# A change to a kernel

A Trainium2 kernel in raw Bass. Each change is traced through the code before it is run; then its result is given, and at the end why.

## The inputs

From the reference program:

~~~python
D_MODEL = 1024
BATCH = 1
SEQ = 256
DEPTH = 2
N_MIXERS = 2
N_CONV_LAYERS = (DEPTH + 1) // 2
N_MLA_LAYERS = DEPTH // 2
N_DENSE_LAYERS = (DEPTH + 1) // 2
N_MOE_LAYERS = DEPTH // 2
CONV_WIDTH = 3
N_HEADS = 8
QK_NOPE_DIM = 128
QK_ROPE_DIM = 64
QK_HEAD_DIM = QK_NOPE_DIM + QK_ROPE_DIM
V_HEAD_DIM = 128
Q_LORA_RANK = 384
KV_LORA_RANK = 256
ROPE_THETA = 10000.0
Q_BLOCK = 128
D_FF_DENSE = 2816
N_EXPERTS = 8
TOP_K = 2
D_FF_EXPERT = 2048
EPS = 1e-6
DEPTH_2 = 1
CHUNK = 64
MEM_LEN = 256
FOX_HEADS = 8
FOX_HEAD_DIM = 64
FOX_WIDTH = FOX_HEADS * FOX_HEAD_DIM
POOL_WIDTH = D_MODEL - FOX_WIDTH
POOL_WINDOWS = (2, 4, 8, 16)
POOL_GROUPS = len(POOL_WINDOWS)
POOL_GROUP_DIM = POOL_WIDTH // POOL_GROUPS
IN_COLS = 3 * FOX_WIDTH + POOL_WIDTH + FOX_HEADS
MEM_HEADS = 4
MEM_HEAD_DIM = 128
MEM_WIDTH = MEM_HEADS * MEM_HEAD_DIM
D_FF = ((-(-8 * D_MODEL // 3) + 255) // 256) * 256
_drawn_inputs = setup_inputs
def setup_inputs(seed=0):
    out = dict(first_inputs(seed))
    for name, value in second_inputs(seed + 1).items():
        if name != "x":
            out[name + "_2"] = value
    return out
def setup_inputs(seed=0):
    import zlib
    import numpy as np
    out = dict(_drawn_inputs(seed))
    spreads = {}
    factors = {'mla_q_a_norm': 8.0,
     'mla_kv_a_norm': 6.504,
     'mla_q_norm': 8.0,
     'mla_k_norm': 7.701,
     'g_q_fox_2': 6.218,
     'g_k_fox_2': 8.0,
     'g_mem_q_2': 8.0,
     'g_mem_kv_2': 8.0,
     'g_q_mem_2': 8.0,
     'g_k_mem_2': 8.0,
     'g_ffn_2': 8.0}
    for name, (base, spread) in spreads.items():
        noise = np.random.default_rng([zlib.crc32(name.encode()), seed]).standard_normal(out[name].shape)
        drawn = base * np.exp(spread * noise) if base else spread * noise
        out[name] = __import__('jax').numpy.asarray(drawn.astype(out[name].dtype))
    for name, factor in factors.items():
        out[name] = (out[name] * factor).astype(out[name].dtype)
    return out
~~~

## The kernel

This version passes the check below. Parts that the changes do not touch are left out, as marked.

~~~python
from contextlib import ExitStack
import concourse.bass as bass
import numpy as np
from concourse import mybir
P = 128
F32 = mybir.dt.float32
F32R = mybir.dt.float32r
I32 = mybir.dt.int32
ALU = mybir.AluOpType
ACT = mybir.ActivationFunctionType
AX = mybir.AxisListType
D = 1024
KD = D // P
T = 2
S = T * P
HALF = 512
# ... lines 17 to 22 left out
AHEAD = 3
# ... lines 24 to 42 left out
C_IDENT, C_MASK, C_BEFORE, C_UPTO, C_ONES, C_IOTA, C_FREQ, C_TIE, C_SEL = np.cumsum(
    [0, P, 3 * P, P, P, P, P, ROPE // 2, E]).tolist()
C_END = C_SEL + FOX_HEADS * P
# ... lines 46 to 68 left out
GAINS = [
# ... lines 70 to 73 left out
N_GAINS = sum(n for _, n in GAINS)
def weight_stream(A):
    def rows(w, k0, kn, c0, n):
# ... lines 77 to 88 left out
    for half in range(2):
# ... lines 90 to 114 left out
        g, part, half = c // 4, c // 2 % 2, c % 2
# ... lines 116 to 121 left out
def build(nc, A, out, upto=None):
# ... lines 123 to 128 left out
    PARTS = ["conv", "ffn1", "mla", "moe", "fox", "mem", "ffn2"]
    parts = PARTS if upto is None else PARTS[:PARTS.index(upto) + 1]
    with ExitStack() as ctx:
        sems = {}
        def sem(name):
            if name not in sems:
                sems[name] = ctx.enter_context(nc.semaphore(name))
            return sems[name]
# ... lines 137 to 142 left out
        xT_hi = sb("xT_hi", [P, KD, S], F32R)
        xT_lo = sb("xT_lo", [P, KD, S], F32R)
        junk = sb("junk", [P, T, D], mybir.dt.bfloat16)
        const = sb("const", [P, C_END])
        gain = sb("gain", [P, N_GAINS])
        eps = sb("eps", [P, 1])
        sumsq = sb("sumsq", [P, T])
        root = sb("root", [P, T])
# ... lines 151 to 167 left out
        ident = const[:, C_IDENT:C_IDENT + P]
# ... lines 169 to 173 left out
        M = {}
# ... lines 175 to 179 left out
        region(gain_rows=[P, P], conv_c=[P, T, HALF], conv_v=[P, T, HALF], conv_b=[P, T, HALF],
               vT=[P, KD, S + 2], conv_t=[P, S], conv_y=[P, 4, S],
               yT_hi=([P, KD, S], F32R), yT_lo=([P, KD, S], F32R))
# ... lines 183 to 201 left out
        region(mem=[P, T, D])
# ... lines 203 to 215 left out
        bank = [ctx.enter_context(nc.psum_tensor(f"bank{i}", [P, HALF], F32)) for i in range(8)]
# ... lines 217 to 224 left out
        W1, W2 = Stream("w1", first), Stream("w2", last)
# ... lines 226 to 231 left out
        def split_high(i, e, stream):
# ... lines 233 to 236 left out
            nc.scalar.activation(w_hi[:, slot, :n], raw[:, slot, :n], ACT.Copy).then_inc(stream.high, 1)
# ... lines 238 to 242 left out
        norm_parts = ["conv", "ffn1", "mla", "moe", "fox", "memkv", "mem", "ffn2"]
        per_norm, ffns = {p: 1 for p in norm_parts}, {"ffn1": 1, "ffn2": 1}
        heads = {"mla": HEADS, "fox": FOX_HEADS, "mem": MEM_HEADS}
        gives = {"xT_turned": (4, per_norm), "xT_high": (4, per_norm), "xT_low": (4, per_norm),
                 "squares": (T, per_norm), "root": (1, per_norm), "rinv": (1, per_norm),
                 "silu_done": (len(FF_GROUPS), ffns), "act_done": (len(FF_GROUPS), ffns),
                 "act_turned": (KF // 2, ffns), "act_high": (KF // 2, ffns), "act_low": (KF // 2, ffns),
                 "x_updated": (4, {p: 1 for p in PARTS}),
                 "left_half_summed": (1, {p: int(p != "moe") for p in PARTS})}
        gives |= {n: (1, heads) for n in ("scores_in_psum", "scores_ready", "exps_done", "probs_ready", "pT_turned", "pT",
                                          "values_in_psum", "value_high", "value_low")}
        def before(part, signal):
            times, by = gives[signal]
            names = list(by)
            return times * sum(by[n] for n in names[:names.index(part)])
        class Splitter:
            def __init__(self, split, stream, end):
                self.split, self.stream, self.end, self.done = split, stream, end, 0
            def ahead(self, i):
                while self.done < min(i + AHEAD + 1, self.end):
                    self.split(self.done, 0, self.stream)
# ... lines 264 to 271 stand in the diff
            return gain[:, GAIN_AT[name] + k:GAIN_AT[name] + k + 1]
        def per_feature(c, n):
# ... lines 274 to 283 stand in the diff
                        load(MOE0 + c, e, W1, *expert_chunk(A, e, c))
                sp.wait_ge(sem("overflow_known"), 1)
                over = sp.value_load(overflow[0:1, 0:1], min_val=0, max_val=1)
                with sp.If(over > 0):
                    with sp.Fori(0, E) as e:
                        for c in range(EXPERT_CHUNKS):
                            load(MOE0 + E * EXPERT_CHUNKS + c, e, W1, *expert_chunk(A, e, c))
                for i, (_, view, k, n) in enumerate(last[:ENDS2]):
                    if i < RING:
                        last_one = MOE0 + E * EXPERT_CHUNKS - 1
                        last_one -= (last_one - i) % RING
                        sp.wait_ge(W1.low, last_one + 1 + over * (E * EXPERT_CHUNKS))
                    load(i, 0, W2, view, k, n)
            for half in range(2):
                sp.wait_ge(sem("x_updated"), before(parts[-1], "x_updated") + 2 * half + 2)
                cols = slice(half * HALF, (half + 1) * HALF)
                sp.dma_start(out[0, :, cols].rearrange("(t p) d -> p t d", p=P), x[:, :, cols])\
                    .then_inc(sem("stored"), 16)
            sp.wait_ge(sem("stored"), 32)
        @block.gpsimd
        def _(pool):
            def small(dst, src, name, scattered=False):
                pool.dma_start(dst, src, allow_slow_non_contiguous=scattered).then_inc(sem("loaded_" + name), 16)
# ... lines 307 to 310 left out
            small(forget_w[:, :, :], A["w_in_2"][0][:, 3 * FOX + HALF:].rearrange("(k p) h -> p k h", p=P), "forget")
            small(forget_b[:, :], A["b_forget_2"][0:1, :].partition_broadcast(P), "forget")
            if "moe" in parts:
                pool.wait_ge(sem("x_updated"), before("mla", "x_updated") + 4)
                small(M["moe_g"][:, :], A["norm_ffn"][1:2, :].partition_broadcast(P), "moe_g")
            if "fox" in parts:
                pool.wait_ge(sem("x_updated"), before("moe", "x_updated") + 4)
                pool.wait_ge(W2.high, 2)
                small(M["mem"][:, :, :], A["mem_2"][0].rearrange("(t p) d -> p t d", p=P), "mem")
# ... lines 320 to 323 left out
        def _(act):
            A_ = nc.scalar.activation
            at = GAIN_AT
            rows = M["gain_rows"]
            def load_rows(name, src, n):
                act.dma_start(rows[at[name]:at[name] + n, :], src).then_inc(sem("loaded_gains"), 16)
            def rows_of(v):
                return v.rearrange("(k p) -> k p", p=P)
            def load_pair(name, src):
# ... lines 333 to 339 stand in the diff
            load_rows("norm_ffn1", rows_of(A["norm_ffn"][1]), 8)
            load_rows("q_a", rows_of(A["mla_q_a_norm"][0]), 3)
            load_rows("kv_a", rows_of(A["mla_kv_a_norm"][0]), 2)
            load_rows("q_nope", A["mla_q_norm"][0:1, :NOPE], 1)
            load_rows("k_nope", A["mla_k_norm"][0:1, :NOPE], 1)
            load_rows("g_mix_2", rows_of(A["g_mix_2"][0]), 8)
            load_pair("g_q_fox", A["g_q_fox_2"])
            load_pair("g_k_fox", A["g_k_fox_2"])
            load_rows("pool_scale", rows_of(A["pool_scale_2"][0]), 4)
            load_rows("g_mem_q", rows_of(A["g_mem_q_2"][0]), 8)
            load_rows("g_mem_kv", rows_of(A["g_mem_kv_2"][0]), 8)
            load_rows("g_q_mem", A["g_q_mem_2"], 1)
            load_rows("g_k_mem", A["g_k_mem_2"], 1)
            load_rows("g_ffn_2", rows_of(A["g_ffn_2"][0]), 8)
            w1, w2 = Splitter(split_high, W1, ENDS1), Splitter(split_high, W2, ENDS2)
# ... lines 355 to 368 stand in the diff
                    ins = A_(junk[:, t, :], src[:, t, :], ACT.Square, accum_out=ss[:, t:t + 1])
                    ins.then_inc(sem("squares"), 1)
                act.wait_ge(sem("squares"), before(p, "squares") + T)
                A_(rt[:, :], ss[:, :], ACT.Sqrt, bias=eps[:, :], scale=1.0 / D).then_inc(sem("root"), 1)
            def ffn(p, w):
                first_chunk, hi = start_of[p + "_up"], M[p + "_hi"]
                norm(p, x, x_ready[p], GAIN_OF[p], xT_hi, sumsq, root)
                act.wait_ge(sem("rinv"), before(p, "rinv") + 1)
                turned = 0
                def act_high(group):
                    nonlocal turned
                    for j in range(FF_GROUPS[group][1] // S):
                        act.wait_ge(sem("act_turned"), before(p, "act_turned") + turned + 1)
                        b = 4 + 2 * (group % 2) + j
                        A_(hi[:, 2 * turned:2 * turned + 2, :].rearrange("p k s -> p (k s)"), bank[b][:, :],
                           ACT.Copy).then_inc(sem("act_high"), 1)
                        turned += 1
                i = first_chunk
                for group, (_, n) in enumerate(FF_GROUPS):
                    parts_of = KD // (CHUNK // n) if CHUNK // n < KD else 1
# ... lines 389 to 397 left out
                w.ahead(i - 1)
                act_high(len(FF_GROUPS) - 1)
                w.ahead(start_of[p + "_down"] + KF // 2 - 1)
            def attention(p, n_heads, blocks, scale, turn, value_part, filler=None):
# ... lines 402 to 411 left out
                def copy_turned(h):
# ... lines 413 to 415 left out
                    A_(pT[:, h % 2, :], bank[7][:, :width], ACT.Copy).then_inc(sem("pT"), 1)
                def value_high(h):
                    act.wait_ge(sem("values_in_psum"), before(p, "values_in_psum") + h + 1)
                    dst, src = value_part(h, xT_hi)
                    A_(dst, src, ACT.Copy).then_inc(sem("value_high"), 1)
                def filled(h):
                    if filler:
                        filler(h)
                for i in range(-2, n_heads + 1):
                    for stage, h in ((turn, i + 2), (copy_turned, i), (value_high, i - 1), (filled, i), (exps, i + 1)):
# ... lines 426 to 441 stand in the diff
                for t in range(T):
                    ins = A_(buf[:, t, :], bank[2 * (q % 2) + t][:, :], ACT.Copy, scale=rinv[:, t:t + 1])
                ins.then_inc(sem(name), 1)
            def conv_v_turned(half):
                for j in range(2):
                    act.wait_ge(sem("conv_v_turned"), 2 * half + j + 1)
                    k = 4 * half + 2 * j
                    A_(M["vT"][:, k:k + 2, 2:], bank[4 + j][:, :].rearrange("p (k s) -> p k s", k=2),
                       ACT.Copy).then_inc(sem("conv_vT"), 1)
            def conv_high(half):
                act.wait_ge(sem("conv_y_done"), 4 * half + 4)
                A_(M["yT_hi"][:, 4 * half:4 * half + 4, :], M["conv_y"][:, :, :], ACT.Copy)\
# ... lines 454 to 459 left out
            w1.ahead(9)
# ... lines 461 to 465 left out
            w1.ahead(start_of["conv_out"] + 3)
            if "ffn1" in parts:
                ffn("ffn1", w1)
            if "mla" in parts:
                dn, q, kv, tmp = M["dn"], M["q"], M["kv"], M["tmp"]
                norm("mla", x, x_ready["mla"], GAIN_OF["mla"], xT_hi, sumsq, root)
                act.wait_ge(sem("rinv"), before("mla", "rinv") + 1)
                i, n = start_of["mla_down"], DOWN_COLS // 2
                for j in range(2):
                    used(w1, i + 2 * j + 1)
                    for t in range(T):
                        ins = A_(dn[:, t, j * n:(j + 1) * n], bank[2 * j + t][:, :n], ACT.Copy,
# ... lines 478 to 532 left out
                def turn(h):
# ... lines 534 to 537 left out
                    A_(M["qkT"][:, h % 2, S:], bank[4][:, S:], ACT.Copy, scale=g("k_nope")).then_inc(sem("mla_qkT"), 1)
# ... lines 539 to 543 left out
            if "moe" in parts:
                h_, rt, rc = M["h"], M["rt"], M["rc"]
                act.wait_ge(sem("loaded_router"), 16)
                A_(router_hi[:, :, :], router[:, :, :], ACT.Copy).then_inc(sem("router_high"), 1)
# ... lines 548 to 553 left out
                def job_high(job, e, dst):
                    act.wait_ge(sem("moe_job"), PROLOGUE_JOBS + job + 1 + JOBS * e)
                    A_(dst, bank[6 + job % 2][:, :], ACT.Copy).then_inc(sem("moe_job_high"), 1)
# ... lines 557 to 564 left out
                def expert(e, more):
                    for c in range(EXPERT_CHUNKS):
                        if c + AHEAD < EXPERT_CHUNKS or more:
                            split_high(MOE0 + c + AHEAD, e, W1)
# ... lines 569 to 578 left out
                    for half in range(2):
                        ins = A_(M["y"][:, half * HALF:(half + 1) * HALF], bank[4 + half][:, :], ACT.Copy)
                    ins.then_inc(sem("moe_y"), 1)
                A_(M["y"][:, :], const[:, :D], ACT.Copy, scale=0.0).then_inc(sem("moe_y"), 1)
# ... lines 583 to 589 left out
                with act.If(over > 0):
                    for c in range(AHEAD):
                        split_high(MOE0 + c, E, W1)
                    with act.Fori(E, 2 * E - 1) as e:
                        expert(e, True)
# ... lines 595 to 603 stand in the diff
                for j in range(2):
                    used(w2, 2 * j + 1)
                    for t in range(T):
                        ins = A_(z[:, t, j * HALF:(j + 1) * HALF], bank[2 * j + t][:, :], ACT.Copy,
# ... lines 608 to 614 stand in the diff
                        .then_inc(sem("fox_head_squares"), 1)
                act.wait_ge(sem("fox_sums"), T)
                A_(M["f_root"][:, :, :], M["f_ss"][:, :, :], ACT.Sqrt, bias=eps[:, :], scale=1.0 / FOX_DIM)\
# ... lines 618 to 622 left out
                w2.ahead(start_of["mem_kv"] - 3)
                for k in range(FOX_HEADS // 2):
                    act.wait_ge(sem("fox_pair_turned"), k + 1)
                    A_(M["fqT"][:, k, :], bank[4 + k % 2][:, :S], ACT.Copy, scale=g("g_q_fox"))
                    A_(M["fkT"][:, k, :], bank[4 + k % 2][:, S:], ACT.Copy, scale=g("g_k_fox"))\
                        .then_inc(sem("fox_qkT"), 1)
                w2.ahead(start_of["mem_kv"] - 1)
                def fox_value(h, o):
                    rows_ = slice(FOX_DIM * (h % 2), FOX_DIM * (h % 2 + 1))
                    return o[rows_, h // 2, :], bank[h // 2 % 2][rows_, :S]
                def beside(h):
                    if 1 <= h <= len(WINDOWS):
                        act.wait_ge(sem("pool_mapped"), h)
                        A_(xT_hi[:, KD // 2 + h - 1, :], bank[5][:, :S], ACT.Copy, scale=g("pool_scale", h - 1))\
                            .then_inc(sem("pool_high"), 1)
                    if h < len(WINDOWS):
# ... lines 639 to 641 left out
                        A_(M["mixed"][:, :], bank[4][:, :S], ACT.Copy).then_inc(sem("pool_mixed_copied"), 1)
                    if h in SPLIT_BESIDE:
                        w2.ahead(start_of["mem_kv"] + SPLIT_BESIDE.index(h))
                    if h == 5:
                        act.wait_ge(W2.used, start_of["mem_kv"] + 2)
                        for t in range(T):
                            ins = A_(M["mkv"][:, t, :MEM], bank[2 + t][:, :], ACT.Copy, scale=M["m_rinv"][:, t:t + 1])
                        ins.then_inc(sem("mem_k_done"), 1)
                attention("fox", FOX_HEADS, [(0, P), (P, 3 * P)], FOX_DIM ** -0.5, lambda h: None, fox_value, beside)
                w2.ahead(start_of["fox_out"])
                def memory_squares(j, src):
                    A_(M["mem_tmp"][:, :T * MEM].rearrange("p (t n) -> p t n", t=T), src, ACT.Square)\
# ... lines 654 to 657 left out
                def turned_pairs(dst, gname, signal, name):
                    for k in range(MEM_HEADS // 2):
                        act.wait_ge(sem(signal), k + 1)
                        A_(dst[:, 2 * k:2 * k + 2, :], bank[4 + k][:, :].rearrange("p (h s) -> p h s", h=2), ACT.Copy,
                           scale=g(gname)).then_inc(sem(name), 1)
                act.wait_ge(sem("mem_k_done"), 1)
                act.wait_ge(sem("value_low"), before("fox", "value_low") + FOX_HEADS)
# ... lines 665 to 668 left out
            if "mem" in parts:
                mq = M["mq"]
                norm("mem", x, x_ready["mem"], GAIN_OF["mem"], xT_hi, sumsq, root)
                act.wait_ge(sem("rinv"), before("mem", "rinv") + 1)
                used(w2, start_of["mem_q"] + 1)
                for t in range(T):
                    ins = A_(mq[:, t, :], bank[t][:, :], ACT.Copy, scale=rinv[:, t:t + 1])
# ... lines 676 to 679 left out
                attention("mem", MEM_HEADS, [(0, S), (S, 2 * S)], MEM_DIM ** -0.5, lambda h: None,
                          lambda h, o: (o[:, h, :], bank[h % 2][:, :S]))
                w2.ahead(start_of["mem_out"] + 1)
            if "ffn2" in parts:
                ffn("ffn2", w2)
        @block.vector
        def _(dve):
# ... lines 687 to 693 left out
            w1, w2 = Splitter(split_low, W1, ENDS1), Splitter(split_low, W2, ENDS2)
            def used(w, i):
                w.ahead(i)
                dve.wait_ge(w.stream.used, i + 1)
            def norm_low(p, gname, lo, hi):
                for b in range(4):
                    dve.wait_ge(sem("xT_high"), before(p, "xT_high") + b + 1)
                    for j in range(2):
                        k = 2 * b + j
                        ins = V.scalar_tensor_tensor(lo[:, k, :], bank[4 + b][:, j * S:(j + 1) * S], g(gname, k),
                                                     hi[:, k, :].bitcast(F32), ALU.mult, ALU.subtract)
                    ins.then_inc(sem("xT_low"), 1)
            def inverse(of, name, n, out_, in_):
# ... lines 707 to 714 stand in the diff
                for half in range(2):
                    if half == 0:
                        dve.wait_ge(sem("left_half_summed"), before(p, "left_half_summed") + 1)
                    else:
                        dve.wait_ge(w.stream.used, last_chunk + 1)
                    for t in range(T):
                        xs = x[:, t, half * HALF:(half + 1) * HALF]
                        V.tensor_tensor(xs, xs, bank[2 * t + half][:, :], ALU.add).then_inc(sem("x_updated"), 1)
                dve.wait_ge(sem("x_updated"), before(p, "x_updated") + 4)
            def ffn(p, w):
                act_, lo, hi = M[p + "_act"], M[p + "_lo"], M[p + "_hi"]
                norm(p)
                turned = 0
                def act_low(group):
                    nonlocal turned
                    for j in range(FF_GROUPS[group][1] // S):
                        dve.wait_ge(sem("act_high"), before(p, "act_high") + turned + 1)
                        b = 4 + 2 * (group % 2) + j
                        pair = slice(2 * turned, 2 * turned + 2)
                        V.tensor_tensor(lo[:, pair, :].rearrange("p k s -> p (k s)"), bank[b][:, :],
                                        hi[:, pair, :].bitcast(F32).rearrange("p k s -> p (k s)"),
# ... lines 736 to 738 left out
                for group, (_, n) in enumerate(FF_GROUPS):
                    parts_of = KD // (CHUNK // n) if CHUNK // n < KD else 1
                    i += 2 * parts_of
                    if group:
                        w.ahead(i - parts_of - 1)
# ... lines 744 to 750 left out
                w.ahead(i - 1)
                act_low(len(FF_GROUPS) - 1)
                residual(p, w, start_of[p + "_down"] + KF // 2 - 1)
            def attention(p, n_heads, blocks, scale, turn, add_bias, value_part, filler=None):
# ... lines 755 to 772 left out
                def value_low(h):
                    dve.wait_ge(sem("value_high"), before(p, "value_high") + h + 1)
                    lo_, src = value_part(h, xT_lo)
                    hi_, _ = value_part(h, xT_hi)
                    V.tensor_tensor(lo_, src, hi_.bitcast(F32), ALU.subtract).then_inc(sem("value_low"), 1)
# ... lines 778 to 782 left out
                                     (filled, i)):
                        if 0 <= h < n_heads:
                            stage(h)
# ... lines 786 to 791 stand in the diff
            freq = const[:, C_FREQ:C_FREQ + ROPE // 2]
            for t in range(T):
                ins = V.tensor_scalar(angle[:, 0, t, :], freq, pos_f[:, t:t + 1], None, ALU.mult)
# ... lines 795 to 803 left out
                link(V.scalar_tensor_tensor(a0, turns[:, :, :], -c, a0, ALU.mult, ALU.add))
            link(V.tensor_scalar(a1, a0, float(np.pi / 2), None, ALU.add))
            link(V.tensor_scalar(turns[:, :, :], a1, float(np.pi), -two_pi, ALU.is_gt, ALU.mult))
# ... lines 807 to 815 stand in the diff
                if half:
                    dve.wait_ge(sem("conv_v_turned"), 2)
                for t in range(T):
# ... lines 819 to 821 left out
            def conv_taps(half):
                if half:
                    dve.wait_ge(sem("conv_y_high"), 1)
                for k in range(4 * half, 4 * half + 4):
# ... lines 826 to 829 left out
                    for tap in (1, 2):
                        link(V.scalar_tensor_tensor(t1, vT[:, k, tap:tap + S], g("conv_w", KD * tap + k), t1,
# ... lines 832 to 837 left out
                part = slice(4 * half, 4 * half + 4)
# ... lines 839 to 841 left out
            w1.ahead(8)
            conv_taps(0)
            conv_v(1)
            w1.ahead(11)
            conv_taps(1)
            residual("conv", w1, start_of["conv_out"] + 3)
            if "ffn1" in parts:
                ffn("ffn1", w1)
            if "mla" in parts:
                dn, q, kv, tmp, rp = M["dn"], M["q"], M["kv"], M["tmp"], M["rope"]
                norm("mla")
                w1.ahead(start_of["mla_down"] + 3)
# ... lines 854 to 934 left out
            if "moe" in parts:
                rt, rc, slot_of, gate_of = M["rt"], M["rc"], M["slot_of"], M["gate_of"]
# ... lines 937 to 1000 left out
                def job_low(job, n_high, e, lo, hi):
                    src = bank[6 + job % 2]
# ... lines 1003 to 1057 left out
                w1.ahead(MOE0)
# ... lines 1059 to 1068 left out
                with dve.If(over > 0):
                    for c in range(AHEAD):
# ... lines 1071 to 1074 left out
                for n, (t, half) in enumerate(((0, 0), (1, 0), (0, 1), (1, 1))):
                    dve.wait_ge(sem("moe_last_scatter"), n + 1)
                    xs = x[:, t, half * HALF:(half + 1) * HALF]
                    V.tensor_tensor(xs, xs, bank[4 + n][:, :], ALU.add).then_inc(sem("x_updated"), 1)
# ... lines 1079 to 1086 stand in the diff
                w2.ahead(1)
                norm_low("memkv", "g_mem_kv", M["memT_lo"], M["memT_hi"])
                inverse("root", "rinv", before("memkv", "rinv") + 1, M["m_rinv"][:, :], M["m_root"][:, :])
                dve.wait_ge(sem("forget_product"), 1)
                V.tensor_copy(M["cT"][:, :], bank[7][:FOX_HEADS, :S]).then_inc(sem("forget_cT"), 1)
                w2.ahead(3)
# ... lines 1093 to 1112 left out
                def fox_group(j):
                    used(w2, 2 * j + 1)
                    for t in range(T):
                        ins = V.tensor_scalar(z[:, t, j * HALF:(j + 1) * HALF], bank[2 * (j % 2) + t][:, :],
# ... lines 1117 to 1177 left out
        def _(pe):
            mm, turn_ = nc.tensor.matmul, nc.tensor.transpose
# ... lines 1180 to 1187 left out
            def tall(w, i, e, xh, xl, k0, kn, n, banks, start, stop, tokens=T, turned_for=None):
                wh, wl = weights(w, i, e)
                for k in range(kn):
                    if turned_for and k % 2 == 0:
                        pe.wait_ge(sem("xT_low"), before(turned_for, "xT_low") + (k0 + k) // 2 + 1)
                    for t in range(tokens):
                        tok = slice(t * P, (t + 1) * P)
# ... lines 1195 to 1198 left out
            def wide(w, i, e, xh, xl, k0, banks, start, stop, tokens=T, halves_signal=None):
                wh, wl = weights(w, i, e)
                for half in range(2):
                    for k in range(2):
                        for t in range(tokens):
                            tok = slice(t * P, (t + 1) * P)
                            cols = slice(k * D + half * HALF, k * D + (half + 1) * HALF)
                            ins = three(bank[banks[2 * t + half]][:, :], xh[:, k0 + k, tok], xl[:, k0 + k, tok],
                                        wh[:, cols], wl[:, cols], start and k == 0, stop and k == 1)
# ... lines 1208 to 1210 left out
            def group(w, i, xh, xl, n, banks, turned_for=None, between=None):
                step = CHUNK // n if CHUNK // n < KD else KD
                for j in range(KD // step):
                    tall(w, i + j, 0, xh, xl, j * step, step, n, banks, j == 0, (j + 1) * step == KD,
                         turned_for=turned_for)
                    if between and j == 0:
                        between()
            def wide_all(w, name, xh, xl, kn, ready):
                for c in range(kn // 2):
                    ready(c)
                    last_one = c == kn // 2 - 1
                    wide(w, start_of[name] + c, 0, xh, xl, 2 * c, (0, 1, 2, 3), c == 0, last_one,
                         halves_signal="left_half_summed" if last_one else None)
# ... lines 1224 to 1230 stand in the diff
                            ins = turn_(bank[4 + b][:, at_:at_ + P], src[:, t, k * P:(k + 1) * P], ident)
                    ins.then_inc(sem("xT_turned"), 1)
            def ffn(p, w):
                norm(p, x, x_ready[p])
                i, turned = start_of[p + "_up"], 0
                def turn_group(gr):
# ... lines 1237 to 1239 left out
                    for j in range(n // S):
                        if gr >= 2:
                            pe.wait_ge(sem("act_low"), before(p, "act_low") + 2 * (gr - 2) + j + 1)
                        for k in range(2):
                            for t in range(T):
                                c0 = (2 * j + k) * P
                                ins = turn_(bank[4 + 2 * (gr % 2) + j][:, (k * T + t) * P:(k * T + t + 1) * P],
                                            M[p + "_act"][:, t, c0:c0 + P], ident)
                        ins.then_inc(sem("act_turned"), 1)
                        turned += 1
                for gr, (_, n) in enumerate(FF_GROUPS):
                    parts_of = KD // (CHUNK // n) if CHUNK // n < KD else 1
                    if gr:
                        pe.wait_ge(sem("silu_done"), before(p, "silu_done") + gr)
                    group(w, i, xT_hi, xT_lo, n, (0, 1), p)
# ... lines 1255 to 1257 left out
                    group(w, i + parts_of, xT_hi, xT_lo, n, (2, 3))
# ... lines 1259 to 1262 left out
            def attention(p, n_heads, blocks, turn, score, value, filler=None):
                def probabilities(h):
# ... lines 1265 to 1267 left out
                    for at_, (a, b) in enumerate(blocks):
                        ins = turn_(bank[7][:, at_ * P:(at_ + 1) * P], M[p + "_p"][:, h % 2, a:b], ident)
# ... lines 1270 to 1278 left out
                    if filler:
                        filler(h)
                for i in range(-2, n_heads + 1):
# ... lines 1282 to 1291 stand in the diff
                        for t in range(T):
                            c0 = (2 * j + k) * P
                            ins = turn_(bank[first_bank + j][:, (k * T + t) * P:(k * T + t + 1) * P],
                                        buf[:, t, c0:c0 + P], ident)
                    ins.then_inc(sem(name), 1)
            norm("conv", x, x_ready["conv"])
            pe.wait_ge(sem("gains_ready"), 1)
            bank_free = [None, None, ("conv_c_done", 1), ("conv_v_done", 1), ("conv_b_done", 1), ("conv_c_done", 2)]
            for q_ in range(6):
                if bank_free[q_]:
# ... lines 1302 to 1307 stand in the diff
                if q_ == 3:
                    pe.wait_ge(sem("conv_b_done"), 1)
                    turn_half(M["conv_b"], 6, "conv_b_turned")
# ... lines 1311 to 1316 left out
            wide_all(W1, "conv_out", M["yT_hi"], M["yT_lo"], KD,
# ... lines 1318 to 1320 left out
            if "mla" in parts:
                dn, q, kv = M["dn"], M["q"], M["kv"]
                norm("mla", x, x_ready["mla"])
                n = DOWN_COLS // 2
                for j in range(2):
                    for c in range(2):
                        tall(W1, start_of["mla_down"] + 2 * j + c, 0, xT_hi, xT_lo, 4 * c, 4, n, (2 * j, 2 * j + 1),
                             c == 0, c == 1, turned_for="mla")
                pe.wait_ge(sem("mla_dn"), 2)
                for b in range(3):
                    for k in range(2 * b, min(2 * b + 2, KQ + KKV)):
                        for t in range(T):
                            ins = turn_(bank[4 + b][:, ((k % 2) * T + t) * P:((k % 2) * T + t + 1) * P],
                                        dn[:, t, k * P:(k + 1) * P], ident)
# ... lines 1335 to 1337 left out
                for c in range(2):
                    wh, wl = weights(W1, start_of["mla_ukv"] + c, 0)
                    for s in range(2):
                        if c:
                            pe.wait_ge(sem("mla_kv_done"), s + 1)
                        for k in range(KKV):
                            cols = slice(k * D + s * HALF, k * D + (s + 1) * HALF)
# ... lines 1345 to 1386 left out
                wide_all(W1, "mla_o", xT_hi, xT_lo, KD, lambda c: pe.wait_ge(sem("value_low"), before("mla", "value_low") + HEADS))
# ... lines 1388 to 1497 left out
            if "fox" in parts:
                z, cs = M["z"], M["cs"]
                norm("fox", x, x_ready["fox"])
                free = [None, None, ("fox_qk_done", 1), ("fox_qk_done", 2)]
                def fox_group(j, between=None):
                    if free[j]:
                        pe.wait_ge(sem(free[j][0]), free[j][1])
# ... lines 1505 to 1511 stand in the diff
                    for k in range(KD):
                        ins = three(bank[7][:FOX_HEADS, :S], forget_hi[:, k, :], forget_lo[:, k, :], xT_hi[:, k, :],
                                    xT_lo[:, k, :], k == 0, k == KD - 1)
# ... lines 1515 to 1517 left out
                for t in range(T):
                    ins = turn_(bank[7][:, S + t * FOX_HEADS:S + (t + 1) * FOX_HEADS], M["cT"][:, t * P:(t + 1) * P],
                                ident[:FOX_HEADS, :FOX_HEADS])
# ... lines 1521 to 1523 left out
                for k in range(FOX_HEADS // 2):
                    if k >= 2:
                        pe.wait_ge(sem("fox_qkT"), k - 1)
                    for j in range(2):
                        for t in range(T):
                            c0 = j * FOX + k * P
                            ins = turn_(bank[4 + k % 2][:, (j * T + t) * P:(j * T + t + 1) * P], z[:, t, c0:c0 + P], ident)
# ... lines 1531 to 1539 left out
                for t in range(T):
                    ins = turn_(b[:FOX_HEADS, t * P:(t + 1) * P], cs[:, 0, t, :], ident)
# ... lines 1542 to 1587 left out
                def value(h):
                    if h >= 4:
                        pe.wait_ge(sem("value_low"), before("fox", "value_low") + h - 3)
# ... lines 1591 to 1595 left out
                attention("fox", FOX_HEADS, CAUSAL, lambda h: None, score, value, beside)
                memory_product(7)
                def turn_memory(src, name):
                    for k in range(MEM_HEADS // 2):
                        for h in range(2):
                            for t in range(T):
                                ins = turn_(bank[4 + k][:, (h * T + t) * P:(h * T + t + 1) * P],
                                            src[:, t, (2 * k + h) * P:(2 * k + h + 1) * P], ident)
                        ins.then_inc(sem(name), 1)
                def before_out(c):
                    pe.wait_ge(sem("value_low"), before("fox", "value_low") + FOX_HEADS)
# ... lines 1607 to 1610 left out
                wide_all(W2, "fox_out", xT_hi, xT_lo, KD, before_out)
            if "mem" in parts:
                mkv, mq = M["mkv"], M["mq"]
                pe.wait_ge(sem("mem_kT"), MEM_HEADS // 2)
                norm("mem", x, x_ready["mem"])
                group(W2, start_of["mem_q"], xT_hi, xT_lo, HALF, (0, 1), "mem")
# ... lines 1617 to 1624 left out
                def value_m(h):
                    if h >= 2:
                        pe.wait_ge(sem("value_low"), before("mem", "value_low") + h - 1)
                    pT = M["mem_pT"][:, h % 2, :]
                    for m in range(T):
                        ins = mm(bank[h % 2][:, :S], mkv[:, m, MEM + h * P:MEM + (h + 1) * P], pT[:, m * S:(m + 1) * S],
                                 start=(m == 0), stop=(m == T - 1))
                    ins.then_inc(sem("values_in_psum"), 1)
                attention("mem", MEM_HEADS, [(0, P), (S, S + P), (P, S), (S + P, 2 * S)], lambda h: None, score_m, value_m)
# ... lines 1634 to 1640 stand in the diff
    return arrays | {"shape_const": const, "shape_bands": bands}
def kernel(**inputs):
    import concourse.bacc as bacc
# ... lines 1644 to 1646 left out
    A = {n[3:]: nc.dram_tensor(n, a.shape, mybir.dt.from_np(a.dtype), kind="ExternalInput").ap()
         for n, a in arrays.items()}
    out = nc.dram_tensor("out_0", (1, S, D), F32, kind="ExternalOutput").ap()
    build(nc, A, out)
    return run_bass_kernel_spmd(nc, [arrays], core_ids=[0]).results[0]["out_0"]
~~~

## The check

Each version is built for the chip and then run in the instruction-level simulator with its race detector on. The run must end, and the outputs must be finite and agree with the reference within bounds. A version can fail by a data race, a semaphore race, a deadlock, NaN or inf, wrong values, a read of memory that it has not written, or a refusal by the build. The simulator fills memory that was never written with NaN and refuses most reads of bytes that still belong to an earlier tile. The race detector takes semaphore waits and drains, with what follows from them, as order. Queue order serves between TensorE's matmuls and transposes, except in the row-tile case below; on another engine it does not order a compute instruction's write after an earlier compute instruction's read, whatever the distance. It also counts as data races, when nothing orders them, two engines on one PSUM bank and 32-partition quadrant, reads included; two matmuls from different row tiles of one tiling mode into one bank and quadrant; and two Pool instructions in which different Q7 cores both read or both write the same 16 partitions, the cores being counted from each operand's start partition. A wait on an engine's compute instruction covers its earlier compute instructions. Most reads of SBUF or PSUM bytes last written under another tensor's name are refused, padding included.

## Change 1, to the kernel above

~~~diff
--- before.py
+++ after.py
@@ -264,8 +264,9 @@
                     self.done += 1
         ENDS1 = MOE0 + AHEAD if "moe" in parts else min(MOE0, start_of.get({"conv": "ffn1_up", "ffn1": "mla_down"}.get(parts[-1], ""), MOE0))
         ENDS2 = {"moe": 0, "fox": start_of["mem_q"], "mem": start_of["ffn2_up"]}.get(parts[-1], len(last))
-        x_ready = {"conv": ("loaded_x", 16, 16)} | {
-            p: ("x_updated", before(p, "x_updated") - 2, before(p, "x_updated")) for p in PARTS[1:]}
+        x_ready = {"conv": (("loaded_x_left", 16), ("loaded_x_right", 16))} | {
+            p: (("x_updated", before(p, "x_updated") - 2), ("x_updated", before(p, "x_updated"))) for p in PARTS[1:]}
+        mem_ready = (("loaded_mem", 16), ("loaded_mem", 16))
         GAIN_OF = {"conv": "norm_mix0", "ffn1": "norm_ffn0", "mla": "norm_mix1", "moe": "norm_ffn1", "fox": "g_mix_2",
                    "mem": "g_mem_q", "ffn2": "g_ffn_2"}
         def g(name, k=0):
@@ -274,10 +275,15 @@
             return c.unsqueeze(len(c.shape)).broadcast_to(list(c.shape) + [n])
         @block.sync
         def _(sp):
-            sp.dma_start(x[:, :, :], A["x"][0].rearrange("(t p) d -> p t d", p=P)).then_inc(sem("loaded_x"), 16)
-            sp.dma_start(const[:, :], A["shape_const"]).then_inc(sem("loaded_const"), 16)
+            sp.dma_start(ident, A["shape_const"][:, :P]).then_inc(sem("loaded_ident"), 16)
+            for half in range(2):
+                cols = slice(half * HALF, (half + 1) * HALF)
+                sp.dma_start(x[:, :, cols], A["x"][0][:, cols].rearrange("(t p) d -> p t d", p=P))\
+                    .then_inc(sem(("loaded_x_left", "loaded_x_right")[half]), 16)
             for i, (_, view, k, n) in enumerate(first[:min(ENDS1, MOE0)]):
                 load(i, 0, W1, view, k, n)
+                if i == 1:
+                    sp.dma_start(const[:, P:], A["shape_const"][:, P:]).then_inc(sem("loaded_const"), 16)
             if "moe" in parts:
                 with sp.Fori(0, E) as e:
                     for c in range(EXPERT_CHUNKS):
@@ -333,7 +339,7 @@
                 for half in (0, 1):
                     act.dma_start(rows[at[name]:at[name] + 1, half * FOX_DIM:(half + 1) * FOX_DIM],
                                   src).then_inc(sem("loaded_gains"), 16)
-            load_rows("norm_mix0", rows_of(A["norm_mix"][0]), 8)
+            act.dma_start(rows[:KD, :], rows_of(A["norm_mix"][0])).then_inc(sem("loaded_first_gain"), 16)
             load_rows("norm_ffn0", rows_of(A["norm_ffn"][0]), 8)
             load_rows("conv_w", A["conv_w"][0].rearrange("w (k p) -> (w k) p", p=P), 24)
             load_rows("norm_mix1", rows_of(A["norm_mix"][1]), 8)
@@ -355,14 +361,16 @@
             def used(w, i):
                 w.ahead(i)
                 act.wait_ge(w.stream.used, i + 1)
-            def norm(p, src, ready, gname, hi, ss, rt, n=D):
+            def norm(p, src, ready, gname, hi, ss, rt, between=None):
                 for b in range(4):
                     act.wait_ge(sem("xT_turned"), before(p, "xT_turned") + b + 1)
                     for j in range(2):
                         k = 2 * b + j
                         ins = A_(hi[:, k, :], bank[4 + b][:, j * S:(j + 1) * S], ACT.Copy, scale=g(gname, k))
                     ins.then_inc(sem("xT_high"), 1)
-                act.wait_ge(sem(ready[0]), ready[2])
+                if between:
+                    between()
+                act.wait_ge(sem(ready[1][0]), ready[1][1])
                 mean_square(p, src, ss, rt)
             def mean_square(p, src, ss, rt):
                 for t in range(T):
@@ -426,16 +434,20 @@
                         if 0 <= h < n_heads:
                             stage(h)
             act.wait_ge(sem("gains_turned"), 1)
-            A_(gain[:, :], bank[0][:, :N_GAINS], ACT.Copy).then_inc(sem("gains_ready"), 1)
+            A_(gain[:, :KD], bank[0][:, :KD], ACT.Copy).then_inc(sem("gains_ready"), 1)
+            act.wait_ge(sem("gains_ready"), 1)
+            w1.ahead(-AHEAD)
+            norm("conv", x, x_ready["conv"], GAIN_OF["conv"], xT_hi, sumsq, root, lambda: w1.ahead(1 - AHEAD))
+            w1.ahead(0)
+            act.wait_ge(sem("gains_turned"), 2)
+            A_(gain[:, KD:], bank[7][:, KD:N_GAINS], ACT.Copy).then_inc(sem("gains_ready"), 1)
             act.wait_ge(sem("angles"), 1)
-            act.wait_ge(sem("gains_ready"), 1)
             for j in range(2):
                 A_(cos2[:, :, j, :], angle[:, 1, :, :], ACT.Sin)
             A_(sin[:, :, :], angle[:, 0, :, :], ACT.Sin).then_inc(sem("rope_tables"), 1)
             act.wait_ge(sem("rope_tables"), 1)
             A_(nsin[:, :, :], sin[:, :, :], ACT.Copy, scale=-1.0).then_inc(sem("rope_tables"), 1)
-            w1.ahead(0)
-            norm("conv", x, x_ready["conv"], GAIN_OF["conv"], xT_hi, sumsq, root)
+            act.wait_ge(sem("gains_ready"), 2)
             act.wait_ge(sem("rinv"), before("conv", "rinv") + 1)
             def conv_gate(q, buf, name):
                 used(w1, 2 * q + 1)
@@ -595,9 +607,9 @@
                     expert(2 * E - 1, False)
             if "fox" in parts:
                 act.wait_ge(W1.used, MOE0 + E * EXPERT_CHUNKS + over * (E * EXPERT_CHUNKS))
-                w2.ahead(0)
+                w2.ahead(-AHEAD)
                 z, cs = M["z"], M["cs"]
-                norm("fox", x, x_ready["fox"], GAIN_OF["fox"], xT_hi, sumsq, root)
+                norm("fox", x, x_ready["fox"], GAIN_OF["fox"], xT_hi, sumsq, root, lambda: w2.ahead(1 - AHEAD))
                 act.wait_ge(sem("loaded_forget"), 32)
                 A_(forget_hi[:, :, :], forget_w[:, :, :], ACT.Copy).then_inc(sem("forget_high"), 1)
                 act.wait_ge(sem("rinv"), before("fox", "rinv") + 1)
@@ -608,7 +620,7 @@
                                  scale=rinv[:, t:t + 1])
                     ins.then_inc(sem("fox_qk_done"), 1)
                     if j == 0:
-                        norm("memkv", M["mem"], ("loaded_mem", 16, 16), "g_mem_kv", M["memT_hi"], M["m_ss"], M["m_root"])
+                        norm("memkv", M["mem"], mem_ready, "g_mem_kv", M["memT_hi"], M["m_ss"], M["m_root"])
                 act.wait_ge(sem("fox_qk_done"), 2)
                 for t in range(T):
                     A_(M["fox_tmp"][:, t * 2 * FOX:(t + 1) * 2 * FOX], z[:, t, :2 * FOX], ACT.Square)\
@@ -707,8 +719,10 @@
                 dve.wait_ge(sem(of), n)
                 V.reciprocal(out_, in_).then_inc(sem(name), 1)
                 dve.wait_ge(sem(name), n)
-            def norm(p):
+            def norm(p, between=None):
                 norm_low(p, GAIN_OF[p], xT_lo, xT_hi)
+                if between:
+                    between()
                 inverse("root", "rinv", before(p, "rinv") + 1, rinv[:, :], root[:, :])
             def residual(p, w, last_chunk):
                 w.ahead(last_chunk)
@@ -786,6 +800,10 @@
             V.memset(eps[:, :], EPS).then_inc(sem("zeroed"), 1)
             V.memset(M["vT"][:, :, 0:2], 0.0).then_inc(sem("zeroed"), 1)
             dve.wait_ge(sem("zeroed"), 2)
+            dve.wait_ge(sem("gains_ready"), 1)
+            w1.ahead(-AHEAD)
+            norm("conv", lambda: w1.ahead(1 - AHEAD))
+            w1.ahead(0)
             dve.wait_ge(sem("loaded_rope"), 48)
             dve.wait_ge(sem("loaded_const"), 16)
             link(V.tensor_copy(pos_f[:, :], pos_i[:, :]))
@@ -807,9 +825,7 @@
             link(V.tensor_tensor(a1, a1, turns[:, :, :], ALU.add))
             V.tensor_scalar(angle[:, :, :, :], angle[:, :, :, :], 3.1415925, -3.1415925, ALU.min, ALU.max)\
                 .then_inc(sem("angles"), 1)
-            dve.wait_ge(sem("gains_ready"), 1)
-            w1.ahead(0)
-            norm("conv")
+            dve.wait_ge(sem("gains_ready"), 2)
             def conv_v(half):
                 used(w1, 6 * half + 3)
                 dve.wait_ge(sem("conv_c_done"), half + 1)
@@ -1079,8 +1095,8 @@
                 dve.wait_ge(sem("x_updated"), before("moe", "x_updated") + 4)
             if "fox" in parts:
                 z, cs = M["z"], M["cs"]
-                w2.ahead(0)
-                norm("fox")
+                w2.ahead(-AHEAD)
+                norm("fox", lambda: w2.ahead(1 - AHEAD))
                 dve.wait_ge(sem("forget_high"), 1)
                 V.tensor_tensor(forget_lo[:, :, :], forget_w[:, :, :], forget_hi[:, :, :].bitcast(F32), ALU.subtract)\
                     .then_inc(sem("forget_low"), 1)
@@ -1224,7 +1240,7 @@
             def norm(p, src, ready):
                 for b in range(4):
                     if b in (0, 2):
-                        pe.wait_ge(sem(ready[0]), ready[1 + b // 2])
+                        pe.wait_ge(sem(ready[b // 2][0]), ready[b // 2][1])
                     for k in (2 * b, 2 * b + 1):
                         for t in range(T):
                             at_ = ((k % 2) * T + t) * P
@@ -1282,10 +1298,9 @@
                     for stage, h in ((turn, i + 2), (scores, i + 1), (filled, i), (values, i - 1), (probabilities, i)):
                         if 0 <= h < n_heads:
                             stage(h)
-            pe.wait_ge(sem("loaded_const"), 16)
-            pe.wait_ge(sem("loaded_gains"), 16 * N_GAIN_LOADS)
-            turn_(bank[0][:, :N_GAINS], M["gain_rows"][:N_GAINS, :], ident[:N_GAINS, :N_GAINS])\
-                .then_inc(sem("gains_turned"), 1)
+            pe.wait_ge(sem("loaded_ident"), 16)
+            pe.wait_ge(sem("loaded_first_gain"), 16)
+            turn_(bank[0][:, :KD], M["gain_rows"][:KD, :], ident[:KD, :KD]).then_inc(sem("gains_turned"), 1)
             def turn_half(buf, first_bank, name):
                 for j in range(2):
                     for k in range(2):
@@ -1302,6 +1317,10 @@
                     pe.wait_ge(sem(bank_free[q_][0]), bank_free[q_][1])
                 pair = (2 * (q_ % 2), 2 * (q_ % 2) + 1)
                 group(W1, 2 * q_, xT_hi, xT_lo, HALF, pair, "conv" if q_ == 0 else None)
+                if q_ == 0:
+                    pe.wait_ge(sem("loaded_gains"), 16 * N_GAIN_LOADS)
+                    turn_(bank[7][:, :N_GAINS], M["gain_rows"][:N_GAINS, :], ident[:N_GAINS, :N_GAINS])\
+                        .then_inc(sem("gains_turned"), 1)
                 if q_ == 2:
                     pe.wait_ge(sem("conv_v_done"), 1)
                     turn_half(M["conv_v"], 4, "conv_v_turned")
@@ -1505,7 +1524,7 @@
                     group(W2, 2 * j, xT_hi, xT_lo, HALF, (2 * (j % 2), 2 * (j % 2) + 1), "fox" if j == 0 else None,
                           between)
                 fox_group(0)
-                norm("memkv", M["mem"], ("loaded_mem", 16, 16))
+                norm("memkv", M["mem"], mem_ready)
                 def forget_product():
                     pe.wait_ge(sem("xT_low"), before("memkv", "xT_low") + 4)
                     pe.wait_ge(sem("forget_low"), 1)
@@ -1634,7 +1653,7 @@
                 wide_all(W2, "mem_out", xT_hi, xT_lo, MEM // P, lambda c: pe.wait_ge(sem("value_low"), before("mem", "value_low") + MEM_HEADS))
             if "ffn2" in parts:
                 ffn("ffn2", W2)
-N_GAIN_LOADS = len(GAINS) + 2
+N_GAIN_LOADS = len(GAINS) - 1 + 2
 def layout(inputs):
     const, bands = shape_constants()
     arrays = {n: np.ascontiguousarray(a) for n, a in inputs.items()}
~~~

### Trace

1. Hunks, in order.
- `x_ready` becomes a pair of (semaphore, value) pairs, and `mem_ready` is added.
- Sync: loads `ident`, then the halves of `x`, on three semaphores. The rest of `const` loads after weight chunk 1.
- ACT loads: the first gain goes into `rows[:KD]` on `loaded_first_gain`.
- ACT `norm` gains `between`, and its ready wait is `ready[1]`.
- ACT main line: `gain[:, :KD]` from bank 0, then split 0, the conv norm with split 1 inside, splits 2 and 3, `gain[:, KD:]` from bank 7, then the angle work. The conv norm moves above `act.wait_ge(sem("angles"), 1)`.
- ACT fox: `w2.ahead(-AHEAD)`, with `between` in the norm. Memkv uses `mem_ready`.
- DVE `norm` gains `between`. The conv norm moves above the angle work, and `gains_ready` 2 is awaited after it. Fox is changed likewise.
- PE `norm` indexes the pairs. The first turn is 8 rows into bank 0; the full turn goes into bank 7 after group 0. Memkv uses `mem_ready`.
- `N_GAIN_LOADS` drops by one.

2. Ready values. PE waits `ready[b // 2]` at b = 0 and b = 2. At b = 0, k = 0..3 reads columns 0..511 of `x`, which is the left load; at b = 2 it reads the right half. For later parts the values are `before - 2` and `before`, the same numbers as the old indices 1 and 2. Memkv is 16 both times. This closes.

3. Constants. PE reads `ident` after `loaded_ident`. The other columns are written under `loaded_const`, which DVE awaits before `freq`. PE no longer waits on `loaded_const` directly. Does a later PE use of the remaining columns have an order? ACT awaits `angles`, which follows DVE's wait, and then gives the conv signals. PE awaits `conv_c_done` at q_ = 2, so the chain exists if that signal is ACT's `conv_gate`; its calls are left out. The two DMA writes touch disjoint columns.

4. Gain loads. The printed ACT calls left on `loaded_gains` are `load_rows` for norm_ffn0, conv_w, norm_mix1, norm_ffn1, q_a, kv_a, q_nope, k_nope, g_mix_2, pool_scale, g_mem_q, g_mem_kv, g_q_mem, g_k_mem and g_ffn_2, which is 15, plus two pairs of 2. That gives 19 increments. With 18 names in `GAINS`, 18 - 1 + 2 = 19. The list itself is left out, as is whether norm_mix0 sits at row 0; the call order agrees with that. Rows sum to 103, within 128 partitions. No missing count is found.

5. Bank 0. PE turns 8 rows into `bank[0][:, :KD]`. ACT copies it after `gains_turned` 1 and gives `gains_ready` 1. PE keeps `pe.wait_ge(sem("gains_ready"), 1)` before group 0 writes banks 0 and 1. This closes.

6. Bank 7. The conv norm's block b = 3 lies there, read by ACT (`xT_high` 4) and DVE (`xT_low` 4). Group 0 with `turned_for="conv"` awaits `(k0 + k) // 2 + 1`, which reaches 4 at k0 + k = 6, before the second gain turn. Is ACT's copy out of bank 7 done before the next PE write there? `turn_half(M["conv_b"], 6, ...)` writes banks 6 and 7 at q_ = 3, after `conv_b_done` 1. The passing structure gives that from ACT's gate copy, later than the gain copy on ACT, and a wait on an engine's compute instruction covers its earlier compute instructions. `gain[:, KD:]` is disjoint from the columns norm_low reads, and its readers wait for `gains_ready` 2.

7. Splits. `ahead(-3)` runs until done = min(1, end), so chunk 0. `ahead(-2)` does chunk 1, and `ahead(0)` does chunks 2 and 3. Is there a cycle? ACT waits `gains_turned` 2; PE gives it after group 0, which needs high and low of chunks 0 and 1 and `xT_low` 4. ACT has done chunks 0..3 by then. DVE does low 0, norm_low, low 1, then waits `root` 1, which ACT gives without any DVE signal visible. Then DVE does low 2 and 3. No cycle. The angle work on DVE starts afterwards and ACT waits for it only later.

8. The moved ACT conv norm ends in `A_(rt[:, :], ss[:, :], ACT.Sqrt, bias=eps[:, :], scale=1.0 / D)`. The bias is a pointer operand in SBUF. It is written by DVE: `V.memset(eps[:, :], EPS).then_inc(sem("zeroed"), 1)`. What orders that write before this read?
- Before the change, ACT waited on `angles` first. DVE gives `angles` after the memset and after its own `zeroed` wait, so the Sqrt was covered.
- After the change, `act.wait_ge(sem("angles"), 1)` stands below the norm.
- The waits ACT now meets before the Sqrt are `gains_turned` 1 (PE), `gains_ready` 1 (ACT), those of splits 0 and 1, `xT_turned` 1..4 (PE), `loaded_x_right` 16 (DMA) and `squares` 2 (ACT). None is printed as `zeroed`.

9. Could one of these carry the DVE memset transitively? PE reaches `xT_turned` 4 after `loaded_ident`, `loaded_first_gain`, `loaded_x_left` and `loaded_x_right`. Those DMAs are issued at the head of the sync and ACT queues with no wait on DVE. PE's first wait on a DVE signal is in group 0, after its norm.

The body of `split_high` is left out. At chunks 0 and 1 no earlier low split or use exists that chunk 0 could wait for, and the first fills of the ring need no release. DVE's `zeroed` wait orders only DVE. The Trainium skill's architecture page says engines have their own instruction streams and synchronize only through semaphores, so being first on the DVE queue gives no order to ACT. On the printed lines, the write of `eps` and the read by Sqrt are unordered.

10. Does the other DVE memset matter? `M["vT"][:, :, 0:2]` is read by DVE's taps after `zeroed` 2. `rinv` is written by DVE after `root` 1, and ACT still awaits `rinv` before the gate. DVE's residual write to `x` follows the chunk use and the root chain, so ACT's squares precede it. These close.

11. Fox. `w2.ahead(-3)` splits chunk 0, then chunk 1 comes after the high copies. The pool queue awaits `W2.high` 2 and then loads `mem`; memkv comes only after fox group 0. ACT gives high 2 without needing `mem`. `used(w2, 1)` later runs `ahead(1)`, chunks 2..4. No cycle here. By then `eps` has long been ordered through `angles`.

12. Weighing. The indices, banks, counts and split order hold. The one fault is the conv norm's read of `eps`: moving it above the `angles` wait removed the only printed order with DVE's memset. In time the memset would very probably land first, since DVE begins with it and ACT must wait for loads, so values stay right and NaN is unlikely. The race detector counts order and not time, so a data race on `eps` is the forecast. The remaining doubt is the unseen body of `split_high`.

Verdict before the run: it fails with a data race (chance of passing: 8 in 100).

### Result

The version failed with a data race.

~~~text
RaceCondition: Single-core race (core 0)
READ(eps) without proper synchronization with prior op WRITE(eps) which is DVE instruction #1, but this READ is only synchronized with DVE instructions through #0.
Prior Instruction I-2260 : DVE Memset out=[dt.float32@eps_set:[[1, 128], [1, 1]]] mode=Const constant=897988541  update:S[zeroed]++1
Current Instruction I-696 : ACT Activation wait:S[squares]>=2 out=[dt.float32@root_set:[[2, 128], [1, 2]]] in=[dt.float32@sumsq_set:[[2, 128], [1, 2]], dt.float32@eps_set:[[1, 128], [1, 1]], 0.0009765625, 0] func=ActivationFunctionType.Sqrt  update:S[root]++1
~~~

## Trying a fix

Steps 8 and 9 found this: DVE instruction #1, I-2260, is the `eps` memset giving `zeroed`; ACT's Sqrt, I-696, waits only on `squares` 2 and is covered through DVE #0. ACT needs `zeroed` 2 before the conv norm, which also covers every later `eps` reader.

~~~diff
--- before.py
+++ after.py
@@ -438,4 +438,5 @@
             act.wait_ge(sem("gains_ready"), 1)
             w1.ahead(-AHEAD)
+            act.wait_ge(sem("zeroed"), 2)
             norm("conv", x, x_ready["conv"], GAIN_OF["conv"], xT_hi, sumsq, root, lambda: w1.ahead(1 - AHEAD))
             w1.ahead(0)
~~~

Both printed increments of `zeroed` must arrive before ACT enters the conv norm, so the `eps` write precedes the Sqrt. DVE gives them before its first printed wait on ACT, `gains_ready` 1, so no cycle forms. Waiting for 2 leaves no uncounted increment among the printed ones. The early stop may still hide a second fault in left-out users of `const` or in the regrouped gain loads; that is the main doubt. Chance of passing: 84 in 100.

The patched version passed the check.

The run confirms that `zeroed` 2 before the conv norm clears the reported race and exposes no second fault; the patched version was not run on a chip. The patch cures the fault and keeps every line of the change. ACT now also waits for the `vT` memset, which the Sqrt does not read. The forecast's doubt about left-out users of `const` and the gain loads did not come true.

## Why change 1 failed

The deciding rule is the check's: semaphore waits and drains, with what follows from them, are order. Before the change `act.wait_ge(sem("angles"), 1)` protected the read of `eps`. The Trainium skill's architecture overview says engines synchronize only through semaphores and calls unsynced access a real hazard. A stale `eps` could spoil `rinv`; the memset stands early and ACT first waits for loads, so a chip would likely read it in time; not run.

The trace in hindsight. The forecast was right and reached the reported pair. Step 8 decided it by asking what orders the `eps` memset before the Sqrt's bias; step 9 followed the remaining waits back and found no DVE signal.

The recount holds: 15 plus 4 gain increments make 19, the rows sum to 103, and `ahead(-3)` covers chunk 0.

Steps 7 and 9 rested on the left-out lines of `split_high`, of which only the copy is printed; the message settles that no split wait carries the memset. Step 4 leaned on the left-out `GAINS`, and steps 3 and 6 on left-out gate calls and `conv_b_done`. The patched version keeps those lines and passes, so the check found no fault there; nor did it in the fox reordering of step 11.

To carry over. When a block is moved above a semaphore wait, list every operand the block reads or writes, small bias pointers included, and find for each the wait, drain or chain of them that still orders the block after the earlier accesses that conflict with it.
